# Two-layer block: gated MLP with spatial mixing, then windowed sink attention

A Trainium2 kernel in Tile, and a series of changes to it. Each change is traced through the code, then its result is given.

The first layer computes its large products with a seven-product block scheme: `v_layer`, `uz_layer` and `out_layer` prepare sums of operand blocks, split each into a high and a low `F32R` part, and `mm3` adds three matmuls per pair in PSUM. The second layer projects q, k, v and z with weights that `Weights` loads and splits ahead, and each `Unit` handles one query block of 128: scores, a softmax with a sink, transposes, and values from the current and the previous block. The score tile holds one 128-wide key axis: `copy_predicated` puts previous-block scores where the key index exceeds the query index. DMAs bring rows into rotating buffers of `wpool`, `st` and `op`, the scalar and vector engines split and evacuate, and gpsimd masks and takes powers. Semaphores come from the framework, which orders reads and writes of one tile by the order of the code and makes a new tile of a tag wait for the release of the old one in its slot.

## The inputs

The reference program's inputs, by name, type and shape:

~~~text
x: float32 [1, 1024, 1024]
a_w_in: float32 [1, 1024, 6144]
a_ln_g: float32 [1, 2048]
a_ln_b: float32 [1, 2048]
a_w_s: float32 [1, 8, 128, 128]
a_b_s: float32 [1, 8, 128]
a_w_out: float32 [1, 2048, 1024]
a_pre_g: float32 [1, 1024]
a_post_g: float32 [1, 1024]
kv_norm_g: float32 [1024]
w_k: float32 [1024, 256]
w_v: float32 [1024, 256]
b_w_in: float32 [1, 1024, 2048]
b_sinks: float32 [1, 16]
b_w_out: float32 [1, 1024, 1024]
b_pre_g: float32 [1, 1024]
b_post_g: float32 [1, 1024]
~~~

## The kernel

This version passes the check below. Parts that the changes do not touch are left out, as marked.

~~~python
from contextlib import ExitStack
import concourse.bass as bass
import concourse.tile as tile
from concourse import mybir
from concourse._compat import with_exitstack
F32 = mybir.dt.float32
F32R = mybir.dt.float32r
BF16 = mybir.dt.bfloat16
U32 = mybir.dt.uint32
AF = mybir.ActivationFunctionType
ALU = mybir.AluOpType
P = 128
D = 1024
S = 1024
TH = 512
NH = S // TH
KT = D // P
AW = 2048
CT = AW // P
G = 8
NB = S // P
EPS = 1e-6
G_PRE, G_LNG, G_LNB, G_KV, G_BPRE = 0, 8, 24, 40, 48
N_GAIN = 56
C_ID, C_BIAS, C_MERGE, C_QS = 0, 128, 640, 768
N_CONST = 770
def step(*gens):
    for g in gens:
        next(g, None)
def chain(*gens):
    for g in gens:
        yield from g
def drain(g):
    for _ in g:
        pass
# ... lines 36 to 55 left out
):
    nc = tc.nc
    PS = bass.MemoryType.PSUM
    big = ctx.enter_context(tc.tile_pool(name="big", bufs=1))
    const = ctx.enter_context(tc.tile_pool(name="const", bufs=1))
    wpool = ctx.enter_context(tc.tile_pool(name="wpool", bufs=2))
    st = ctx.enter_context(tc.tile_pool(name="st", bufs=2))
    psum = ctx.enter_context(tc.tile_pool(name="psum", bufs=4, space=PS))
    dram = ctx.enter_context(tc.tile_pool(name="dram", bufs=1, space=bass.MemoryType.DRAM))
    def bank(tag, name):
        return psum.tile([P, 512], F32, tag=tag, name=name)
    h1d = [[dram.tile([P, D], F32, name=f"h1d{h}_{t}") for t in range(4)] for h in range(NH)]
    gn = const.tile([P, N_GAIN], F32, name="gn")
    nc.scalar.dma_start(out=gn, in_=gains)
    ident = const.tile([P, P], F32, name="ident")
    ones = const.tile([P, P], F32, name="ones")
    nc.vector.memset(ones, 1.0)
    small = const.tile([P, 5], F32, name="small")
# ... lines 74 to 76 left out
    def raw_tile(name):
        return wpool.tile([P, 1024], F32, tag="raw", name=f"raw_{name}", bufs=3)
    def wload(src, name):
        raw = raw_tile(name)
        nc.sync.dma_start(out=raw, in_=src)
        return raw
    def split(hi, lo, src):
        nc.scalar.activation(hi, src, AF.Copy)
        nc.vector.tensor_tensor(lo, src, hi.bitcast(F32), ALU.subtract)
    def split_scaled(hi, lo, src, g):
        nc.scalar.activation(hi, src, AF.Copy, scale=g)
        nc.vector.scalar_tensor_tensor(lo, src, g, hi.bitcast(F32), ALU.mult, ALU.subtract)
    class Weights:
        def __init__(self):
            self.order = []
            q, z = ([(wqz[i, m], "q") for m in range(8)] for i in range(2))
            kv = [(wkv[kp], f"kv{kp}") for kp in range(4)]
            self.order += q + kv + z + kv + q + z
            self.order += [(wo_b[gd, cp], "") for gd in range(2) for cp in range(4)]
            self.raw, self.done, self.at = [], [], 0
        def load(self, i):
            while len(self.raw) <= min(i, len(self.order) - 1):
                n = len(self.raw)
                src, kind = self.order[n]
                self.raw.append(wload(src, f"w{n}"))
        def split(self, i):
            while len(self.done) <= min(i, len(self.order) - 1):
                n = len(self.done)
                self.load(n)
                raw, kind = self.raw[n], self.order[n][1]
                hi = wpool.tile([P, 1024], F32R, tag="whi", name=f"whi{n}")
                lo = wpool.tile([P, 1024], F32R, tag="wlo", name=f"wlo{n}")
                halves = [slice(kk * 512, kk * 512 + 512) for kk in range(2)]
                if kind == "q":
                    rv = raw.rearrange("p (k c) -> p k c", k=KT)
                    g = gn[:, G_BPRE:G_BPRE + KT].unsqueeze(2).broadcast_to([P, KT, P])
                    nc.gpsimd.tensor_tensor(rv, rv, g, ALU.mult)
                if kind[:2] == "kv":
                    for kk, cs in enumerate(halves):
                        split_scaled(hi[:, cs], lo[:, cs], raw[:, cs], gain(G_KV, 2 * int(kind[2:]) + kk))
                else:
                    split(hi, lo, raw)
                self.done.append((hi, lo))
        def get(self):
            self.split(self.at)
            self.at += 1
            return self.done[self.at - 1]
        def ahead(self):
            self.split(self.at)
            self.load(self.at + 1)
    def gain(c, k):
        return gn[:, c + k:c + k + 1]
    weights = Weights()
    def wnext():
        w = weights.get()
        weights.ahead()
        return w
    def mm3(out, a_hi, a_lo, b_hi, b_lo, start, stop):
        nc.tensor.matmul(out, lhsT=a_hi, rhs=b_hi, start=start, stop=False, skip_group_check=True)
        nc.tensor.matmul(out, lhsT=a_hi, rhs=b_lo, start=False, stop=False, skip_group_check=True)
        nc.tensor.matmul(out, lhsT=a_lo, rhs=b_hi, start=False, stop=stop, skip_group_check=True)
    def pair(tag, name):
        return (big.tile([P, KT, TH], F32R, tag=tag + "a", name=name + "_hi"),
                big.tile([P, KT, TH], F32R, tag=tag + "b", name=name + "_lo"))
    def rstd(dst, ss, name, n=4):
        nc.vector.tensor_scalar(dst, ss, 1.0 / D, EPS, ALU.mult, ALU.add)
        nc.gpsimd.tensor_tensor(dst, dst, nhalf[:, :n], ALU.pow)
    def sumsq(acc, src, name):
        j = st.tile([P, src.shape[-1]], BF16, tag="junk", name=f"junk_{name}", bufs=1)
        nc.scalar.activation(j, src, AF.Square, accum_out=acc)
    def load_tok(src, name):
        t = st.tile([P, D], F32, tag="xt", name=name)
        nc.sync.dma_start(out=t, in_=src)
        return t
    def xrow(h, t):
        return x[h * TH + t * P:h * TH + (t + 1) * P, :]
    HT = KT // 2
    def add(out, a, b, op, eng=None):
        (eng or nc.vector).tensor_tensor(out, a, b, op)
    def copy(out, a):
        nc.scalar.activation(out, a, AF.Copy)
    def xrow(h, t):
        return x[h * TH + t * P:h * TH + (t + 1) * P, :]
    class Ring:
        def __init__(self, *places):
            self.places, self.at = places, 0
        def take(self, name):
            self.at += 1
            return self.places[(self.at - 1) % len(self.places)](name)
    def raw_of(pool, tag, bufs):
        return lambda name: pool.tile([P, 1024], F32, tag=tag, name=f"{tag}_{name}", bufs=bufs)
    def pair_of(pool, t, bufs):
        return lambda name: [pool.tile([P, 1024], F32R, tag=t + e, name=f"{t}{e}_{name}", bufs=bufs)
                             for e in ("hi", "lo")]
    def split_piece(ring, src, name):
        hi, lo = (t[:, 0:src.shape[-1]] for t in ring.take(name))
        split(hi, lo, src)
        return hi, lo
    def load(t, src):
        nc.sync.dma_start(out=t, in_=src)
        return t
    def sum_tile(name):
        return st.tile([P, 1024], F32, tag="xt", name=name)
    SLOT = {1: "P2a", 2: "P2b", 6: "P0a", 5: "P0b", 7: "P3a", 4: "P3b"}
    T = {}
    def t_alloc(m):
        if m in SLOT:
            t = big.tile([P, 2, HT, TH], F32R, tag=SLOT[m], name=f"T{m}")
            T[m] = (t[:, 0], t[:, 1])
        else:
            T[m] = tuple(big.tile([P, HT, TH], F32R, tag=f"P1_{i}", name=f"T{m}_{i}") for i in range(2))
    rx = [const.tile([P, 4], F32, name=f"rx{h}") for h in range(NH)]
    r1 = [const.tile([P, 4], F32, name=f"r1_{h}") for h in range(NH)]
    mv = const.tile([P, NB, 2], F32, name="mv")
    ve = const.tile([P, NB], F32, name="ve")
    vd = dram.tile([NB, P, AW], F32, name="vd")
    td = {m: dram.tile([8, P, TH], F32, name=f"td{m}") for m in range(1, 8)}
    def x_stats(h, raws):
        ss = const.tile([P, 4], F32, name=f"ssx{h}")
        for t in range(4):
            xs = load(raws.take(f"xs{h}_{t}"), xrow(h, t))
            sumsq(ss[:, t:t + 1], xs, f"x{h}_{t}")
            if t < 3:
                yield
        rstd(rx[h], ss, f"x{h}")
        yield
    bc = const.tile([P, NH, TH], F32, tag="gpost", name="bc")
    def broadcast_rstd():
        for h in range(NH):
            dg = sum_tile(f"dg{h}")[:, 0:512].rearrange("p (a b) -> p a b", a=4)
            for j in range(4):
                nc.vector.tensor_scalar(dg[:, j], ident, rx[h][:, j:j + 1], None, ALU.mult)
            ps = bank("s", f"bc{h}")
            nc.tensor.matmul(ps, lhsT=ones, rhs=dg.rearrange("p a b -> p (a b)"), start=True, stop=True)
            copy(bc[:, h], ps)
    uv_ctx = ExitStack()
    uv = uv_ctx.enter_context(tc.tile_pool(name="uv", bufs=1, reuse_waits="tile"))
    def shared(i, shape, dtype, name):
        return uv.tile(shape, dtype, tag=f"shared{i}", name=name)
    def v_layer(ahead):
        vp_ctx = ExitStack()
        vp = vp_ctx.enter_context(tc.tile_pool(name="vp", bufs=1, reuse_waits="tile"))
# ... lines 219 to 221 left out
        xa = big.tile([P, 2, HT, TH], F32, tag="P3b", name="xa")
        xb = big.tile([P, HT, TH], F32, tag="P1_1", name="xb")
        tch = big.tile([P, HT, TH], F32, tag="P1_0", name="tch")
        sch = None
        def xload(dst, l, j, k0, n):
            src = xT[(l * HT + k0) * P:(l * HT + k0 + n) * P, j * TH:(j + 1) * TH]
            nc.sync.dma_start(out=dst[:, k0:k0 + n], in_=src.rearrange("(k p) t -> p k t", p=P))
        def g(l, k):
            return gain(G_PRE, l * HT + k)
        def x22(u, name):
            r = raws.take(name).rearrange("p (k t) -> p k t", k=2)
            src = xT[(HT + 2 * u) * P:(HT + 2 * u + 2) * P, TH:2 * TH]
            nc.sync.dma_start(out=r, in_=src.rearrange("(k p) t -> p k t", p=P))
            return r
        def t_split(m, u, src):
            ks = slice(2 * u, 2 * u + 2)
            split(T[m][0][:, ks], T[m][1][:, ks], src)
        def t_prep(m, u):
            if u == 0:
                t_alloc(m)
            ks = (2 * u, 2 * u + 1)
            if m in (1, 2):
                l = m - 1
                src = xa[:, 0] if m == 1 else xb
                for k in ks:
                    split_scaled(T[m][0][:, k], T[m][1][:, k], src[:, k], g(l, k))
            elif m == 5:
                for k in ks:
                    nc.scalar.activation(xa[:, 0, k], xa[:, 0, k], AF.Copy, scale=g(0, k))
                    nc.vector.scalar_tensor_tensor(tch[:, k], xa[:, 1, k], g(0, k), xa[:, 0, k],
                                                   ALU.mult, ALU.subtract)
                t_split(m, u, tch[:, ks[0]:ks[0] + 2])
            elif m == 6:
                r = x22(u, f"x22a{u}")
                for i, k in enumerate(ks):
                    nc.vector.scalar_tensor_tensor(tch[:, k], r[:, i], g(1, k), tch[:, k], ALU.mult, ALU.subtract)
                t_split(m, u, tch[:, ks[0]:ks[0] + 2])
            elif m == 7:
                t = xa[:, 0, ks[0]:ks[0] + 2]
                add(t, tch[:, ks[0]:ks[0] + 2], t, ALU.subtract)
                t_split(m, u, t)
            elif m == 4:
                for k in ks:
                    nc.vector.scalar_tensor_tensor(tch[:, k], xb[:, k], g(1, k), tch[:, k], ALU.mult, ALU.subtract)
                t_split(m, u, tch[:, ks[0]:ks[0] + 2])
            else:
                r = x22(u, f"x22c{u}")
                for i, k in enumerate(ks):
                    split_scaled(T[m][0][:, k], T[m][1][:, k], r[:, i], g(1, k))
        def s_prep(Q, m, u):
            def raw(i, n):
                return load(raws.take(f"{Q}{m}{u}_{i}{n}"), wv_in[2 * Q + i, n])
            name = f"{Q}{m}{u}"
            if m in (1, 2, 4):
                return split_piece(pieces, raw(m // 4, u + 2 * (m > 1)), name)
            s = sch[:, 2 * u:2 * u + 2].rearrange("p a b -> p (a b)")
            if m == 5:
                add(s, raw(1, u), raw(1, 2 + u), ALU.add)
            elif m == 6:
                add(s, s, raw(0, u), ALU.subtract)
            elif m == 7:
                s3 = raw(1, 2 + u)
                add(s3, s3, s, ALU.subtract)
                s = s3
            else:
                add(s, raw(0, 2 + u), s, ALU.subtract)
            return split_piece(pieces, s, name)
        stats = vp.tile([P, NB, 4, 6], F32, name="bst")
        def emit(slot_, i, j, t, Q):
            qd = 2 * Q + i
            nc.vector.bn_stats(stats[:, 4 * j + t, qd], slot_)
            nc.scalar.dma_start(out=vd[4 * j + t, :, qd * 512:(qd + 1) * 512], in_=slot_)
        def done(out, src, i, j, t, Q):
            nc.scalar.activation(out, src, AF.Gelu_apprx_tanh, scale=rx[j][:, t:t + 1])
            emit(out, i, j, t, Q)
        ORDER = (1, 2, 5, 6, 7, 4, 3)
        steps = [(Q, m, u) for Q in range(2) for m in ORDER for u in range(2)]
        ready = {}
        def prep(n):
            nonlocal sch
            if n >= len(steps):
                return
            Q, m, u = steps[n]
            if (m, u) == (5, 0):
                sch = big.tile([P, HT, TH], F32, tag="P1_2", name=f"sch{Q}")
            if Q == 0:
                t_prep(m, u)
            ready[n] = s_prep(Q, m, u)
        t_alloc(1)
        xload(xa[:, 0], 0, 0, 0, 1)
        r0 = raws.take("v0")
        load(r0[:, 0:512], wv_in[0, 0][:, 0:512])
        xload(xa[:, 0], 0, 0, 1, 1)
        load(r0[:, 512:1024], wv_in[0, 0][:, 512:1024])
        xload(xa[:, 0], 0, 0, 2, 2)
        p0 = pieces.take("v0")
        for k in range(2):
            cs = slice(k * 512, k * 512 + 512)
            split_scaled(T[1][0][:, k], T[1][1][:, k], xa[:, 0, k], g(0, k))
            split(p0[0][:, cs], p0[1][:, cs], r0[:, cs])
        ready[0] = p0
        r1_ = load(raws.take("v1"), wv_in[0, 1])
        for k in range(2, 4):
            split_scaled(T[1][0][:, k], T[1][1][:, k], xa[:, 0, k], g(0, k))
        ready[1] = split_piece(pieces, r1_, "v1")
        xload(xb, 1, 0, 0, 2)
        prep(2)
        xload(xb, 1, 0, 2, 2)
        side = chain(x_stats(0, raws), x_stats(1, raws))
# ... lines 331 to 333 left out
        for n, (Q, m, u) in enumerate(steps):
# ... lines 335 to 362 left out
            for t in range(4):
# ... lines 364 to 370 left out
                elif m == 6:
                    if t == 0:
                        e6 = big.tile([P, 4, TH], F32, tag="P1_3", name=f"ve6_{Q}")
# ... lines 374 to 399 left out
    def uz_layer():
        w = pair_of(wpool, "w", 2)
        def half_of(i):
            def take(name):
                t = shared(i, [P, 2, 1024], F32R, f"uzhilo{i}_{name}")
                return [t[:, 0], t[:, 1]]
            return take
        pieces = Ring(w, half_of(0), w, half_of(1))
        slots, taken = [], [0]
        def slot():
            taken[0] += 1
            return slots[(taken[0] - 1) % len(slots)]
        quads = [(g, zz) for g in range(G) for zz in range(2)]
        raws, ops, acc = {}, {}, {}
        def fetch(q):
            if q < len(quads):
                g, zz = quads[q]
                raws[q] = [wload(wuz_in[zz, 2 * g + i], f"uz{q}_{i}") for i in range(2)]
        def prep1(q):
            if q >= len(quads):
                return
            r0, r1 = raws[q]
            ops[q] = {}
            hi, lo = split_piece(pieces, r0, f"g1_{q}")
            for i, m in enumerate((1, 2)):
                ops[q][m] = (hi[:, i * 512:(i + 1) * 512], lo[:, i * 512:(i + 1) * 512])
        def prep2(q):
            if q >= len(quads):
                return
            r0, r1 = raws[q]
            a11, a12, a21, a22 = (r[:, i * 512:(i + 1) * 512] for r in (r0, r1) for i in range(2))
            f, f2 = sum_tile(f"f{q}"), sum_tile(f"f2_{q}")
            s2, s1 = f[:, 0:512], f[:, 512:1024]
            s3, s4 = f2[:, 0:512], f2[:, 512:1024]
            add(s1, a21, a22, ALU.add, nc.gpsimd)
            add(s2, s1, a11, ALU.subtract, nc.gpsimd)
            hi, lo = split_piece(pieces, f, f"g2_{q}")
            for i, m in enumerate((6, 5)):
                ops[q][m] = (hi[:, i * 512:(i + 1) * 512], lo[:, i * 512:(i + 1) * 512])
            add(s3, a11, a21, ALU.subtract, nc.gpsimd)
            add(s4, a12, s2, ALU.subtract, nc.gpsimd)
            raws[q] = (f2, a22)
        def prep3(q):
            if q >= len(quads):
                return
            f2, a22 = raws.pop(q)
            hi, lo = split_piece(pieces, f2, f"g3_{q}")
            for i, m in enumerate((7, 3)):
                ops[q][m] = (hi[:, i * 512:(i + 1) * 512], lo[:, i * 512:(i + 1) * 512])
            ops[q][4] = split_piece(pieces, a22, f"g4_{q}")
        def product(q, m, ps, first):
            hi, lo = ops[q][m]
            for k in range(HT):
                cs = slice(k * P, (k + 1) * P)
                mm3(ps, hi[:, cs], lo[:, cs], T[m][0][:, k], T[m][1][:, k], first and k == 0, k == HT - 1)
        def scale(s, j):
            add(s, s, bc[:, j], ALU.mult)
        grp = {}
        def group_consts(g):
            d = grp[g] = {}
            d["vg"] = vg = big.tile([P, NB, 256], F32, tag="P1_2", name=f"vg{g}")
            nc.sync.dma_start(out=vg, in_=vd[:, :, g * 256:(g + 1) * 256].rearrange("n p c -> p n c"))
            d["wc"] = wc = up.tile([P, P], F32, tag="wc", name=f"wc{g}", bufs=2)
            nc.sync.dma_start(out=wc, in_=ws_t[:, g])
            bsb = up.tile([P, P], F32, tag="bsb", name=f"bsb{g}", bufs=1)
# ... lines 465 to 469 left out
            for i in range(2):
                t1 = up.tile([P, P], F32, tag=f"t1{i}", name=f"t1_{g}{i}", bufs=1)
                nc.vector.scalar_tensor_tensor(t1, ps, gain(G_LNB, 2 * g + i), bsb, ALU.mult, ALU.add)
                d["t1"].append(t1)
        def normalise(g):
            vg = grp[g]["vg"]
            for n in range(NB):
                nc.vector.tensor_scalar(vg[:, n], vg[:, n], mv[:, n, 0:1], ve[:, n:n + 1], ALU.subtract, ALU.mult)
# ... lines 478 to 488 left out
        def finish(g, i, j):
            z = grp[g][1][i, j]
            nc.scalar.activation(z, z, AF.Silu)
            add(z, z, grp[g][0][i, j], ALU.mult)
            m = {(0, 0): 1, (1, 0): 2, (1, 1): 3}.get((i, j))
            if m:
                nc.sync.dma_start(out=td[m][g], in_=z)
        def sums(g):
            z = grp[g][1]
            for m, d, a, b in ((5, (0, 1), (0, 1), (0, 0)), (6, (1, 1), (1, 1), (0, 1)),
                               (7, (0, 0), (1, 1), (0, 0)), (4, (1, 0), (1, 0), (1, 1))):
                add(z[d], z[a], z[b], ALU.subtract, nc.gpsimd)
                nc.sync.dma_start(out=td[m][g], in_=z[d])
        def second(q, c):
            a = bank("s", f"ua{q}")
            product(q, 2, a, True)
            add(c[0, 0], c[0, 0], a, ALU.add)
            scale(c[0, 0], 0)
# ... lines 507 to 513 left out
        up = up_ctx.enter_context(tc.tile_pool(name="up", bufs=1, reuse_waits="tile"))
        more = up.tile([P, 6, TH], F32, name="uz_slots")
        four = big.tile([P, 4, TH], F32, tag="P1_3", name="uz_slots4")
# ... lines 517 to 588 left out
    def post_gain(src, name):
        g = const.tile([P, D], F32, tag="gpost", name=name)
        nc.sync.dma_start(out=g, in_=src.partition_broadcast(P))
        return g
    def yo_alloc(tags, name):
        t = [big.tile([P, 2, D], F32, tag=f"P1_{i}", name=f"{name}_{i}") for i in tags]
        return [t[i // 2][:, i % 2] for i in range(4)]
    def load_tok(src, name):
        t = st.tile([P, D], F32, tag="xt", name=name)
        nc.sync.dma_start(out=t, in_=src)
        return t
    def evac_out(yo, ss, ps, t, gd, gp, name):
        cs = slice(gd * 512, gd * 512 + 512)
        sumsq(ss[:, gd, t:t + 1], ps, f"{name}_{gd}_{t}")
        nc.vector.tensor_tensor(yo[:, cs], ps, gp[:, cs], ALU.mult)
    def chain_a(h, yo, ss, xs=None):
        r = const.tile([P, 4], F32, tag="rpa", name=f"rpa{h}")
        nc.vector.tensor_tensor(r, ss[:, 0], ss[:, 1], ALU.add)
        rstd(r, r, f"pa{h}")
        s1 = const.tile([P, 4], F32, tag="s1", name=f"s1_{h}")
        for t in range(4):
            xt = xs[t] if xs else load_tok(xrow(h, t), f"xa{h}_{t}")
            nc.vector.scalar_tensor_tensor(yo[t], yo[t], r[:, t:t + 1], xt, ALU.mult, ALU.add)
            nc.sync.dma_start(out=h1d[h][t], in_=yo[t])
            sumsq(s1[:, t:t + 1], yo[t], f"h1{h}_{t}")
            yield
        rstd(r1[h], s1, f"h1{h}")
        yield
    def norm_h1(h, n, yo=None):
        for t in range(4):
            if yo is None:
                xt = load_tok(h1d[h][t], f"hb{h}_{t}")
                src = xt
            else:
                xt = st.tile([P, D], F32, tag="xt", name=f"hb{h}_{t}")
                src = yo[t]
            nc.vector.tensor_scalar(xt, src, r1[h][:, t:t + 1], None, ALU.mult)
            yield
            for kq in range(2):
                ps = bank("s", f"nt{h}_{t}_{kq}").rearrange("p (k t) -> p k t", k=4)
                for k in range(4):
                    c = (kq * 4 + k) * P
                    nc.tensor.transpose(ps[:, k], xt[:, c:c + P], ident)
                sl = (slice(None), slice(kq * 4, kq * 4 + 4), slice(t * P, (t + 1) * P))
                split(n[0][sl], n[1][sl], ps)
            yield
    def out_layer():
        op_ctx = ExitStack()
        op = op_ctx.enter_context(tc.tile_pool(name="op", bufs=1, reuse_waits="tile"))
        gp = post_gain(a_post, "gpa")
        sch = op.tile([P, 8, TH], F32, name="scho")
        hl = [big.tile([P, 4, 1024], F32R, tag=t, name=f"ohilo{t}") for t in ("P0a", "P0b")]
        more = [big.tile([P, 4, 1024], F32, tag=t, name=f"oraw{t}") for t in ("P2a", "P2b")]
        w, raw = pair_of(wpool, "w", 2), raw_of(wpool, "raw", 3)
        def at(t, i, n):
            return lambda name: [t[:, j] for j in range(i, i + n)] if n > 1 else t[:, i]
        t_raws = Ring(*[at(more[0], i, 1) for i in range(4)])
        s_raws = Ring(raw, raw, raw, *[at(more[1], i, 1) for i in range(4)])
        t_pieces = Ring(at(hl[0], 0, 2), at(hl[0], 2, 2), at(hl[1], 0, 2))
        s_pieces = Ring(w, at(hl[1], 2, 2), w)
        tmps = Ring(raw_of(op, "tmp", 2))
        def t_prep(m, u):
            t = t_raws.take(f"t{m}{u}")
            load(t.rearrange("p (a b) -> p a b", a=2), td[m][2 * u:2 * u + 2].rearrange("a p b -> p a b"))
            return split_piece(t_pieces, t, f"t{m}{u}")
        def fetch(dst, u, i, l):
            src = wo_a[i, 2 * u:2 * u + 2, :, l * 512:(l + 1) * 512]
            return load(dst.rearrange("p (c d) -> p c d", c=2), src.rearrange("c p d -> p c d"))
        def s_view(u):
            return sch[:, 2 * u:2 * u + 2].rearrange("p a b -> p (a b)")
        def s_prep(m, u):
            i, l = {1: (0, 0), 2: (0, 1), 3: (0, 1), 5: (0, 0), 6: (0, 0)}.get(m, (1, 1))
            r = s_raws.take(f"o{m}{u}")
            fetch(r, u, i, l)
            s = s_view(u)
            if m == 6:
                add(s, s, r, ALU.subtract, nc.gpsimd)
            elif m == 7:
                d = tmps.take(f"o{m}{u}")
                add(d, r, s, ALU.subtract, nc.gpsimd)
                s = d
            elif m == 5:
                d = tmps.take(f"o{m}{u}")
                add(d, s, r, ALU.add)
                s = d
            elif m == 3:
                add(s, r, s, ALU.subtract)
            else:
                s = r
            if m == 2:
                a22 = s_raws.take(f"o1_{u}")
                fetch(a22, u, 1, 1)
                add(s_view(u), s_view(u), a22, ALU.add, nc.gpsimd)
            return split_piece(s_pieces, s, f"s{m}{u}")
        steps = [(m, u) for m in (1, 2, 6, 7, 4, 5, 3) for u in range(4)]
        ready = {}
        def prep(n):
            if n < len(steps):
                ready[n] = (t_prep(*steps[n]), s_prep(*steps[n]))
        yo = [None, None]
        ss = [const.tile([P, 2, 4], F32, name=f"ssa{h}") for h in range(2)]
        side = iter(())
        half = [slice(0, 512), slice(512, 1024)]
        def done(t, i, j, dst):
            sumsq(ss[j][:, i, t:t + 1], dst, f"oa{i}{j}_{t}")
            add(dst, dst, gp[:, half[i]], ALU.mult)
        prep(0)
        prep(1)
        for u in range(4):
            fetch(s_view(u), u, 1, 0)
        for n, (m, u) in enumerate(steps):
            if (m, u) == (4, 0):
                xs = [load(op.tile([P, D], F32, tag="xo", name=f"xo{t}", bufs=2) if t > 1 else
                           st.tile([P, D], F32, tag="xt", name=f"xo{t}"), xrow(0, t)) for t in range(4)]
            if u == 0:
                if m == 1:
                    bank_b = [bank("s", f"ob_{t}") for t in range(4)]
                elif m in (2, 5):
                    bank_c = [bank("mm", f"oc{m}_{t}") for t in range(4)]
            ps = bank_b if m in (1, 6, 7, 4) else bank_c
            (thi, tlo), (shi, slo) = ready.pop(n)
            for kk in range(2):
                cs = slice(kk * 512, kk * 512 + 512)
                k = 2 * u + kk
                for t in range(4):
                    ts_ = slice(kk * 512 + t * P, kk * 512 + (t + 1) * P)
                    mm3(ps[t], thi[:, ts_], tlo[:, ts_], shi[:, cs], slo[:, cs],
                        m in (1, 2, 5) and k == 0, k == 7)
                step(side)
            prep(n + 2)
            if u < 3:
                continue
            for t in range(4):
                if m == 1:
                    if t == 0:
                        yo[0] = yo_alloc((0, 1), "yoa0")
                    copy(yo[0][t][:, half[0]], ps[t])
                elif m == 2:
                    dst = yo[0][t][:, half[0]]
                    add(dst, dst, ps[t], ALU.add)
                    done(t, 0, 0, dst)
# ... lines 730 to 735 left out
                elif m == 4:
                    evac_out(yo[0][t], ss[0], ps[t], t, 1, gp, "oa10")
                elif m == 5:
                    dst = yo[1][t][:, half[1]]
                    add(dst, dst, ps[t], ALU.add)
                    done(t, 1, 1, dst)
                else:
                    dst = yo[1][t][:, half[0]]
                    add(dst, dst, ps[t], ALU.add)
                    done(t, 0, 1, dst)
            if m == 4:
                n0 = pair("P3", "n0")
                side = chain(chain_a(0, yo[0], ss[0], xs), iter(range(2)), norm_h1(0, n0, yo[0]))
        drain(side)
        op_ctx.close()
        return n0, yo[1], ss[1]
    warm = bank("s", "warm")
    for _ in range(8):
        nc.tensor.matmul(warm[:, 0:P], lhsT=ones, rhs=ones, start=True, stop=True)
    nc.scalar.dma_start(out=ident, in_=consts[:, C_ID:C_ID + P])
    uz = uz_layer()
    v_layer(uz)
    drain(uz)
    uv_ctx.close()
    n0, yo, ss = out_layer()
    bp = ctx.enter_context(tc.tile_pool(name="bp", bufs=1))
    bias = bp.tile([P, 4, P], F32, name="bias")
    nc.sync.dma_start(out=bias.rearrange("p a b -> p (a b)"), in_=consts[:, C_BIAS:C_BIAS + 512])
    mrg = bp.tile([P, P], F32, name="mrg")
    nc.sync.dma_start(out=mrg, in_=consts[:, C_MERGE:C_MERGE + P])
    neg = bp.tile([P, P], F32, name="neg")
    nc.vector.memset(neg, -1e30)
    kh = [bp.tile([P, 2, S], F32R, name=f"kh{i}") for i in range(2)]
    kl = bp.tile([P, 2, S], F32R, name="kl")
    qsc = bp.tile([P, 2], F32, name="qsc")
    nc.sync.dma_start(out=qsc, in_=consts[:, C_QS:C_QS + 2])
    snk = bp.tile([P, 4, 4], F32, name="snk")
    nc.sync.dma_start(out=snk.rearrange("p a b -> p (a b)"), in_=sinks.partition_broadcast(P))
    nc.vector.tensor_scalar(snk, snk, -1.0, None, ALU.mult)
    half = [slice(0, 64), slice(64, P)]
    vt = big.tile([P, NB, 256], F32, tag="P1_1", name="vt")
    def qz_tile(h, which, m, n):
        hi, lo = wnext()
        ps = bank("mm", f"qz{h}_{which}_{m}")
        for k in range(KT):
            cs = slice(k * P, (k + 1) * P)
            mm3(ps, hi[:, cs], lo[:, cs], n[0][:, k], n[1][:, k], k == 0, k == KT - 1)
            if k % 2 == 1 and k < KT - 1:
                yield
        return ps
# ... lines 786 to 795 left out
    def z_phase(h, n, z, m0, m1):
        for m in range(m0, m1):
            ps = yield from qz_tile(h, 1, m, n)
            zt = z[m // 4]
            nc.scalar.activation(zt[:, m % 4], ps, AF.Copy)
            if m % 2 == 1:
                zs = zt[:, m % 4 - 1:m % 4 + 1]
                nc.scalar.activation(zs, zs, AF.Silu)
            yield
    def kv_phase(h, n):
        pk = [bank("mm", f"pk{h}_{i}") for i in range(2)]
        pv = [bank("mm", f"pv{h}_{i}") for i in range(2)]
        for kp in range(4):
            hi, lo = wnext()
            for kk in range(2):
# ... lines 811 to 818 left out
                for t4 in range(4):
                    ts_ = slice(t4 * P, (t4 + 1) * P)
                    mm3(pv[t4 // 2][:, (t4 % 2) * 256:(t4 % 2) * 256 + 256], nh[:, ts_], nl[:, ts_],
                        hi[:, vs], lo[:, vs], k == 0 and t4 % 2 == 0, k == KT - 1 and t4 % 2 == 1)
                yield
        hs = slice(h * TH, (h + 1) * TH)
        for i in range(2):
            for par in range(2):
                rw, ot = half[par], half[1 - par]
                nc.scalar.activation(kh[par][rw, i, hs], pk[i][rw], AF.Copy)
                nc.scalar.activation(kh[par][ot, i, hs], pk[i][rw], AF.Copy)
                nc.vector.tensor_tensor(kl[rw, i, hs], pk[i][rw], kh[par][rw, i, hs].bitcast(F32), ALU.subtract)
            nc.vector.tensor_copy(vt[:, h * 4 + 2 * i:h * 4 + 2 * i + 2].rearrange("p a b -> p (a b)"), pv[i])
    class Unit:
        def __init__(self, b, p, gp, q, z):
            self.b, self.p, self.gp, self.q, self.z = b, p, gp, q, z
            self.id = f"{b}_{p}_{gp}"
        def scores(self):
            b, p, gp, q = self.b, self.p, self.gp, self.q
            bs_ = slice((b % 4) * P, (b % 4 + 1) * P)
            w0 = 0 if b > 0 else P
            pr = bp.tile([P, 4, P + 1], F32, tag="pr", name=f"pr{self.id}", bufs=2)
            mx = bp.tile([P, 2, 2], F32, tag="mx", name=f"mx{self.id}", bufs=2)
# ... lines 842 to 852 left out
            for g in range(2):
                m = p * 4 + gp * 2 + g
                for par in range(2):
                    rw = half[par]
                    nc.tensor.matmul(pss[par][:, g, w0:256], lhsT=q[par][rw, m, bs_], rhs=kl[rw, p, ks],
                                     start=False, stop=g == 1, skip_group_check=True)
            for par in range(2):
                ps = pss[par]
                c = ps[:, :, P:256]
                nc.vector.copy_predicated(c, mrg.bitcast(U32).unsqueeze(1).broadcast_to([P, 2, P]),
                                          ps[:, :, 0:P] if b > 0 else neg.unsqueeze(1).broadcast_to([P, 2, P]))
                kv = 2 * p + par
                for g in range(2):
                    gg = 2 * gp + g
                    nc.vector.tensor_tensor_reduce(pr[:, 2 * par + g, 0:P], c[:, g], bias[:, gg], -(4.0 ** -kv),
                                                   snk[:, kv, gg:gg + 1], ALU.add, ALU.min, mx[:, par, g:g + 1])
            dn = bp.tile([P, 2, 2], F32, tag="dn", name=f"dn{self.id}", bufs=2)
            for i in range(4):
                nc.scalar.activation(pr[:, i], pr[:, i], AF.Exp, bias=mx[:, i // 2, i % 2:i % 2 + 1], scale=-1.0,
                                     accum_out=dn[:, i // 2, i % 2:i % 2 + 1])
            self.pr, self.dn = pr, dn
        def normalise(self):
            dn, pv = self.dn, self.pr[:, :, 0:P]
            nc.vector.reciprocal(dn, dn)
            nc.vector.tensor_tensor(pv, pv, dn.rearrange("p a b -> p (a b)").unsqueeze(2).broadcast_to([P, 4, P]),
                                    ALU.mult)
        def transposes(self):
            pt = bank("s", f"pt{self.id}")
            for i in range(4):
                nc.tensor.transpose(pt[:, i * P:(i + 1) * P], self.pr[:, i, 0:P], ident)
            ptv = pt.rearrange("p (a b) -> p a b", a=4)
            self.pc = pc = bp.tile([P, 4, P], F32, tag="pc", name=f"pc{self.id}")
            nc.scalar.activation(pc, ptv, AF.Copy)
            if self.b > 0:
                self.pp = bp.tile([P, 4, P], F32, tag="pp", name=f"pp{self.id}")
                nc.gpsimd.affine_select(self.pp, pc, [[0, 4], [-1, P]], ALU.is_ge, 0.0, base=-1, channel_multiplier=1)
            nc.gpsimd.affine_select(pc, pc, [[0, 4], [1, P]], ALU.is_ge, 0.0, base=0, channel_multiplier=-1)
        def values(self):
            b, p, gp, q, z = self.b, self.p, self.gp, self.q, self.z
            bs_ = slice((b % 4) * P, (b % 4 + 1) * P)
            o = bank("s", f"o{self.id}")
            for par in range(2):
                kv = 2 * p + par
                rw = slice(par * 64, par * 64 + 64)
                gs = slice(2 * par, 2 * par + 2)
                vs = slice(kv * 64, kv * 64 + 64)
                nc.tensor.matmul(o[rw, 0:256], lhsT=vt[:, b, vs],
                                 rhs=self.pc[:, gs].rearrange("p a b -> p (a b)"), start=True, stop=b == 0)
                if b > 0:
                    nc.tensor.matmul(o[rw, 0:256], lhsT=vt[:, b - 1, vs],
                                     rhs=self.pp[:, gs].rearrange("p a b -> p (a b)"), start=False, stop=True)
            ms = slice(p * 4 + gp * 2, p * 4 + gp * 2 + 2)
            yt = bp.tile([P, 2, P], F32, tag="pp", name=f"yt{self.id}")
            nc.vector.tensor_tensor(yt, o[:, 0:256].rearrange("p (a b) -> p a b", a=2),
                                    z[p][:, gp * 2:gp * 2 + 2, bs_], ALU.mult)
            split(q[0][:, ms, bs_], q[1][:, ms, bs_], yt)
    def attn(h, q, z, fill, total, late=0):
        taken = [0, 0]
        n = 30 if late else 36
        def more():
            taken[0] += 1
            while taken[1] < min(total, total * taken[0] / n) + late * max(0, taken[0] - n):
                taken[1] += 1
                step(fill)
# ... lines 917 to 928 left out
    def out_b0(y, yo, gp):
        ss = const.tile([P, 2, 4], F32, tag="ss", name="ssb0")
        for gd in range(2):
            ps = [bank("mm", f"ob0_{gd}_{t}") for t in range(4)]
            for cp in range(4):
                hi, lo = wnext()
                for j in range(2):
                    m = 2 * cp + j
                    cs = slice(j * 512, j * 512 + 512)
                    for t in range(4):
                        ts_ = slice(t * P, (t + 1) * P)
                        mm3(ps[t], y[0][:, m, ts_], y[1][:, m, ts_], hi[:, cs], lo[:, cs], m == 0, m == 7)
                        if t == 1:
                            yield
                    yield
            for t in range(4):
                evac_out(yo[t], ss, ps[t], t, gd, gp, "ob0")
        return ss
    def final(h, t, yo, ss):
        er = const.tile([P, 2], F32, tag="ef", name=f"ef{h}_{t}", bufs=2)
        e, r = er[:, 0:1], er[:, 1:2]
        nc.vector.tensor_scalar(e, ss[:, 0, t:t + 1], 1.0 / D, EPS, ALU.mult, ALU.add)
        nc.vector.tensor_scalar(r, ss[:, 1, t:t + 1], 1.0 / D, e, ALU.mult, ALU.add)
        nc.gpsimd.tensor_tensor(r, r, nhalf[:, 0:1], ALU.pow)
        xt = load_tok(h1d[h][t], f"hf{h}_{t}")
        for i in range(2):
            cs = slice(i * 512, i * 512 + 512)
            nc.vector.scalar_tensor_tensor(yo[:, cs], yo[:, cs], r, xt[:, cs], ALU.mult, ALU.add)
            if (h, t) == (1, 3) or i == 1:
                cs = cs if (h, t) == (1, 3) else slice(0, D)
                nc.sync.dma_start(out=out[h * TH + t * P:h * TH + (t + 1) * P, cs], in_=yo[:, cs])
    def out_b1(y, yo, gp, ss0, yo0):
        ss = const.tile([P, 2, 4], F32, tag="ss", name="ssb1")
        for gd in range(2):
            w = pair("P2" if gd == 0 else "P0", f"wob{gd}")
            wv = [a.rearrange("p (c j) d -> p c j d", j=2) for a in w]
            for cp in range(4):
                raw = wload(wo_b[gd, cp], f"ob1_{gd}_{cp}").rearrange("p (j d) -> p j d", j=2)
                split(wv[0][:, cp], wv[1][:, cp], raw)
            for t in range(4):
                ps = bank("mm", f"ob1_{gd}_{t}")
                ts_ = slice(t * P, (t + 1) * P)
                for m in range(8):
                    mm3(ps, y[0][:, m, ts_], y[1][:, m, ts_], w[0][:, m], w[1][:, m], m == 0, m == 7)
                    if m % 2 == 1 and m < 7:
                        yield
                evac_out(yo[t], ss, ps, t, gd, gp, "ob1")
                if gd == 0:
                    final(0, t, yo0[t], ss0)
                else:
                    final(1, t, yo[t], ss)
                yield
    side = chain_a(1, yo, ss)
    q0 = pair("P0", "q0")
    main = q_phase(0, n0, q0)
# ... lines 984 to 986 left out
    drain(side)
    gp = post_gain(b_post, "gpb")
    drain(kv_phase(0, n0))
    n1 = pair("P2", "n1")
    z0, z1 = ([big.tile([P, 4, TH], F32, tag=f"P1_{2 * i}", name=f"z{h}_{i}") for i in range(2)]
# ... lines 992 to 1000 left out
    def tail():
        yo = yo_alloc((3, 0), "yb0")
        ss = yield from out_b0(q0, yo, gp)
        yield from out_b1(q1, yo_alloc((1, 2), "yb1"), gp, ss, yo)
# ... lines 1005 to 1007 left out
def _layouts(i):
    import numpy as np
    def c(a):
        return np.ascontiguousarray(a)
# ... lines 1012 to 1024 left out
    wob = wob.reshape(4, 2, P, 2, 512).transpose(3, 0, 2, 1, 4).reshape(2, 4, P, 1024)
    r = np.arange(P)[:, None]
    j = np.arange(P)[None, :]
    dist = np.where(j <= r, r - j, r - j + P).astype(f)
    slopes = np.array([2.0 ** (-8.0 * (h + 1) / 16) for h in range(4)], f)
    cst = np.zeros((P, N_CONST), f)
    cst[:, C_ID:C_ID + P] = np.eye(P, dtype=f)
    cst[:, C_BIAS:C_BIAS + 512] = (-slopes[None, :, None] * dist[:, None, :]).reshape(P, 512)
    cst[:, C_MERGE:C_MERGE + P] = (j > r).astype(f)
    for p in range(2):
        cst[0:64, C_QS + p] = 0.125 * 4.0 ** (2 * p)
        cst[64:P, C_QS + p] = 0.125 * 4.0 ** (2 * p + 1)
    return {
        "x": c(i["x"][0]), "xT": c(i["x"][0].T), "wv_in": c(v), "wuz_in": c(uz), "wo_a": c(wo),
        "gains": c(gains), "a_post": c(i["a_post_g"][0]), "b_post": c(i["b_post_g"][0]),
        "ws_t": c(wst), "bs": c(i["a_b_s"][0].reshape(-1)), "wkv": c(kv), "wqz": c(qz), "wo_b": c(wob),
        "sinks": c(i["b_sinks"][0]), "consts": cst,
    }
def kernel(**inputs):
# ... lines 1044 to 1050 left out
    for name, a in _layouts({k: _np.asarray(v) for k, v in inputs.items()}).items():
        arrays[f"in_{name}_dram"] = a
        args.append(nc.dram_tensor(f"in_{name}_dram", a.shape, _mybir.dt.from_np(a.dtype), kind="ExternalInput").ap())
    args.append(nc.dram_tensor("out_0_dram", (S, D), F32, kind="ExternalOutput").ap())
# ... lines 1055 to 1059 left out
~~~

## The check

Each version is built for the chip and then run in the instruction-level simulator with its race detector on. The run must end, and the outputs must be finite and agree with the reference within bounds. A version can fail by a data race (a PSUM bank conflict among them), a semaphore race, a deadlock, NaN or inf, wrong values, a read of memory that it has not written, or a refusal by the build. The simulator fills memory that was never written with NaN and refuses most reads of bytes that still belong to an earlier tile. Tile gives a tile its slot at its first write; tiles of one tag take their slots in the order in which the code first writes them, while other ready work may be reordered; a deadlock over slots is found when the kernel is built.

## Change 1, to the kernel above

~~~diff
--- before.py
+++ after.py
@@ -864,11 +864,13 @@
                 kv = 2 * p + par
                 for g in range(2):
                     gg = 2 * gp + g
-                    nc.vector.tensor_tensor_reduce(pr[:, 2 * par + g, 0:P], c[:, g], bias[:, gg], -(4.0 ** -kv),
-                                                   snk[:, kv, gg:gg + 1], ALU.add, ALU.min, mx[:, par, g:g + 1])
+                    nc.vector.tensor_tensor_reduce(pr[:, 2 * par + g, 0:P], c[:, g], bias[:, gg], 4.0 ** -kv,
+                                                   snk[:, kv, gg:gg + 1], ALU.add, ALU.max, mx[:, par, g:g + 1])
+            nm = bp.tile([P, 2, 2], F32, tag="nm", name=f"nm{self.id}", bufs=2)
             dn = bp.tile([P, 2, 2], F32, tag="dn", name=f"dn{self.id}", bufs=2)
+            nc.vector.tensor_scalar(nm, mx, -1.0, None, ALU.mult)
             for i in range(4):
-                nc.scalar.activation(pr[:, i], pr[:, i], AF.Exp, bias=mx[:, i // 2, i % 2:i % 2 + 1], scale=-1.0,
+                nc.scalar.activation(pr[:, i], pr[:, i], AF.Exp, bias=nm[:, i // 2, i % 2:i % 2 + 1],
                                      accum_out=dn[:, i // 2, i % 2:i % 2 + 1])
             self.pr, self.dn = pr, dn
         def normalise(self):
~~~

The change computes the softmax shift as a running maximum of positively scaled scores, negates it into a new tile `nm`, and lets `Exp` take `nm` as bias without `scale=-1.0`. Two things are to be checked: whether `nm` holds the negated final `mx` of its own unit when each `Exp` reads it, and whether the sink values in `snk` carry the sign that the new maximum and `Exp` expect.

Each `scores` call makes `mx` and `nm` as new tiles with `bufs=2`. For each `par` and `g`, one `tensor_tensor_reduce` writes one of the four columns `mx[:, par, g:g + 1]`. `nc.vector.tensor_scalar(nm, mx, -1.0, None, ALU.mult)` stands after both loops and reads all four, and the four `Exp` index `nm` as `mx` is indexed. So `nm` is the negated final `mx` of its own unit, and the first place holds.

`pr` is `[P, 4, P + 1]`. The reduction writes columns `0:P`, while each `Exp` reads all of `pr[:, i]`, column P included, and sums it into `dn`. No hunk touches what fills that column, so its value v is unchanged. The kernel above took exp(-v + mx) from it, which is the sink's term only for v = -sink.

The changed `Exp` takes exp(v + nm), so the exponent is -sink - max instead of sink - max. The line `nc.vector.tensor_scalar(snk, snk, -1.0, None, ALU.mult)` also stays, so the maximum starts from -sink. `dn` then holds the wrong sink term, and every row that `normalise` divides by it is wrong wherever the sink is not 0, query 0 with its single key included.

Verdict: it gives wrong values.

Result: the version gave wrong values.

~~~text
output 0 (1, 1024, 1024): relative error 7.521e-02 (under 2e-2 is asked for); farthest at (0, 0, 484): 2.2262110710144043 for 3.5399010181427
~~~

## Change 2, to the kernel above

~~~diff
--- before.py
+++ after.py
@@ -22,8 +22,8 @@
 EPS = 1e-6
 G_PRE, G_LNG, G_LNB, G_KV, G_BPRE = 0, 8, 24, 40, 48
 N_GAIN = 56
-C_ID, C_BIAS, C_MERGE, C_QS = 0, 128, 640, 768
-N_CONST = 770
+C_ID, C_BIAS, C_MERGE, C_PREV, C_QS = 0, 128, 640, 768, 896
+N_CONST = 898
 def step(*gens):
     for g in gens:
         next(g, None)
@@ -317,8 +317,11 @@
         p0 = pieces.take("v0")
         for k in range(2):
             cs = slice(k * 512, k * 512 + 512)
-            split_scaled(T[1][0][:, k], T[1][1][:, k], xa[:, 0, k], g(0, k))
-            split(p0[0][:, cs], p0[1][:, cs], r0[:, cs])
+            nc.scalar.activation(T[1][0][:, k], xa[:, 0, k], AF.Copy, scale=g(0, k))
+            nc.vector.tensor_copy(p0[0][:, cs], r0[:, cs])
+            nc.vector.scalar_tensor_tensor(T[1][1][:, k], xa[:, 0, k], g(0, k), T[1][0][:, k].bitcast(F32),
+                                           ALU.mult, ALU.subtract)
+            nc.vector.tensor_tensor(p0[1][:, cs], r0[:, cs], p0[0][:, cs].bitcast(F32), ALU.subtract)
         ready[0] = p0
         r1_ = load(raws.take("v1"), wv_in[0, 1])
         for k in range(2, 4):
@@ -763,6 +766,8 @@
     nc.sync.dma_start(out=bias.rearrange("p a b -> p (a b)"), in_=consts[:, C_BIAS:C_BIAS + 512])
     mrg = bp.tile([P, P], F32, name="mrg")
     nc.sync.dma_start(out=mrg, in_=consts[:, C_MERGE:C_MERGE + P])
+    mprev = bp.tile([P, P], F32, name="mprev")
+    nc.sync.dma_start(out=mprev, in_=consts[:, C_PREV:C_PREV + P])
     neg = bp.tile([P, P], F32, name="neg")
     nc.vector.memset(neg, -1e30)
     kh = [bp.tile([P, 2, S], F32R, name=f"kh{i}") for i in range(2)]
@@ -771,7 +776,6 @@
     nc.sync.dma_start(out=qsc, in_=consts[:, C_QS:C_QS + 2])
     snk = bp.tile([P, 4, 4], F32, name="snk")
     nc.sync.dma_start(out=snk.rearrange("p a b -> p (a b)"), in_=sinks.partition_broadcast(P))
-    nc.vector.tensor_scalar(snk, snk, -1.0, None, ALU.mult)
     half = [slice(0, 64), slice(64, P)]
     vt = big.tile([P, NB, 256], F32, tag="P1_1", name="vt")
     def qz_tile(h, which, m, n):
@@ -864,11 +868,13 @@
                 kv = 2 * p + par
                 for g in range(2):
                     gg = 2 * gp + g
-                    nc.vector.tensor_tensor_reduce(pr[:, 2 * par + g, 0:P], c[:, g], bias[:, gg], -(4.0 ** -kv),
-                                                   snk[:, kv, gg:gg + 1], ALU.add, ALU.min, mx[:, par, g:g + 1])
+                    nc.vector.tensor_tensor_reduce(pr[:, 2 * par + g, 0:P], c[:, g], bias[:, gg], 4.0 ** -kv,
+                                                   snk[:, kv, gg:gg + 1], ALU.add, ALU.max, mx[:, par, g:g + 1])
+            nm = bp.tile([P, 2, 2], F32, tag="nm", name=f"nm{self.id}", bufs=2)
             dn = bp.tile([P, 2, 2], F32, tag="dn", name=f"dn{self.id}", bufs=2)
+            nc.vector.tensor_scalar(nm, mx, -1.0, None, ALU.mult)
             for i in range(4):
-                nc.scalar.activation(pr[:, i], pr[:, i], AF.Exp, bias=mx[:, i // 2, i % 2:i % 2 + 1], scale=-1.0,
+                nc.scalar.activation(pr[:, i], pr[:, i], AF.Exp, bias=nm[:, i // 2, i % 2:i % 2 + 1],
                                      accum_out=dn[:, i // 2, i % 2:i % 2 + 1])
             self.pr, self.dn = pr, dn
         def normalise(self):
@@ -883,10 +889,10 @@
             ptv = pt.rearrange("p (a b) -> p a b", a=4)
             self.pc = pc = bp.tile([P, 4, P], F32, tag="pc", name=f"pc{self.id}")
             nc.scalar.activation(pc, ptv, AF.Copy)
+            nc.gpsimd.affine_select(pc, pc, [[0, 4], [1, P]], ALU.is_ge, 0.0, base=0, channel_multiplier=-1)
             if self.b > 0:
                 self.pp = bp.tile([P, 4, P], F32, tag="pp", name=f"pp{self.id}")
-                nc.gpsimd.affine_select(self.pp, pc, [[0, 4], [-1, P]], ALU.is_ge, 0.0, base=-1, channel_multiplier=1)
-            nc.gpsimd.affine_select(pc, pc, [[0, 4], [1, P]], ALU.is_ge, 0.0, base=0, channel_multiplier=-1)
+                nc.vector.tensor_tensor(self.pp, ptv, mprev.unsqueeze(1).broadcast_to([P, 4, P]), ALU.mult)
         def values(self):
             b, p, gp, q, z = self.b, self.p, self.gp, self.q, self.z
             bs_ = slice((b % 4) * P, (b % 4 + 1) * P)
@@ -944,19 +950,23 @@
             for t in range(4):
                 evac_out(yo[t], ss, ps[t], t, gd, gp, "ob0")
         return ss
-    def final(h, t, yo, ss):
+    def final_rstd(h, t, ss):
         er = const.tile([P, 2], F32, tag="ef", name=f"ef{h}_{t}", bufs=2)
         e, r = er[:, 0:1], er[:, 1:2]
         nc.vector.tensor_scalar(e, ss[:, 0, t:t + 1], 1.0 / D, EPS, ALU.mult, ALU.add)
         nc.vector.tensor_scalar(r, ss[:, 1, t:t + 1], 1.0 / D, e, ALU.mult, ALU.add)
         nc.gpsimd.tensor_tensor(r, r, nhalf[:, 0:1], ALU.pow)
+        return r
+    def final(h, t, yo, ss, r=None):
+        r = final_rstd(h, t, ss) if r is None else r
         xt = load_tok(h1d[h][t], f"hf{h}_{t}")
         for i in range(2):
             cs = slice(i * 512, i * 512 + 512)
             nc.vector.scalar_tensor_tensor(yo[:, cs], yo[:, cs], r, xt[:, cs], ALU.mult, ALU.add)
             if (h, t) == (1, 3) or i == 1:
                 cs = cs if (h, t) == (1, 3) else slice(0, D)
-                nc.sync.dma_start(out=out[h * TH + t * P:h * TH + (t + 1) * P, cs], in_=yo[:, cs])
+                (nc.scalar if (h, t, i) == (1, 3, 1) else nc.sync).dma_start(
+                    out=out[h * TH + t * P:h * TH + (t + 1) * P, cs], in_=yo[:, cs])
     def out_b1(y, yo, gp, ss0, yo0):
         ss = const.tile([P, 2, 4], F32, tag="ss", name="ssb1")
         for gd in range(2):
@@ -972,11 +982,17 @@
                     mm3(ps, y[0][:, m, ts_], y[1][:, m, ts_], w[0][:, m], w[1][:, m], m == 0, m == 7)
                     if m % 2 == 1 and m < 7:
                         yield
-                evac_out(yo[t], ss, ps, t, gd, gp, "ob1")
+                r = None
+                if (gd, t) == (1, 3):
+                    sumsq(ss[:, gd, t:t + 1], ps, "ob1_last")
+                    r = final_rstd(1, t, ss)
+                    nc.vector.tensor_tensor(yo[t][:, 512:1024], ps, gp[:, 512:1024], ALU.mult)
+                else:
+                    evac_out(yo[t], ss, ps, t, gd, gp, "ob1")
                 if gd == 0:
                     final(0, t, yo0[t], ss0)
                 else:
-                    final(1, t, yo[t], ss)
+                    final(1, t, yo[t], ss, r)
                 yield
     side = chain_a(1, yo, ss)
     q0 = pair("P0", "q0")
@@ -1031,6 +1047,7 @@
     cst[:, C_ID:C_ID + P] = np.eye(P, dtype=f)
     cst[:, C_BIAS:C_BIAS + 512] = (-slopes[None, :, None] * dist[:, None, :]).reshape(P, 512)
     cst[:, C_MERGE:C_MERGE + P] = (j > r).astype(f)
+    cst[:, C_PREV:C_PREV + P] = (r > j).astype(f)
     for p in range(2):
         cst[0:64, C_QS + p] = 0.125 * 4.0 ** (2 * p)
         cst[64:P, C_QS + p] = 0.125 * 4.0 ** (2 * p + 1)
~~~

The change uses positive scores and sinks in the softmax, masks `pp` with a constant `mprev`, moves some opening splits to the vector engine, and reorders the last output tile. Two things are to be checked: whether `snk`, `mx` and `nm` share one sign convention up to `Exp`, and whether `mprev`, loaded from `C_PREV`, selects from `ptv` exactly the previous-block keys the old `affine_select` kept.

`snk` is loaded from `sinks` and no longer multiplied by -1.0, so what is read from it is +sink. Column P of `pr` is filled in left-out lines; it must have held -sink for the old `Exp`, and `snk`, the one printed tile loaded from `sinks`, held that value, so it now gives +sink there too. `tensor_tensor_reduce` scales by `4.0 ** -kv` and folds with `ALU.max` from `snk`, so `pr` holds s and `mx` holds max(sink, s). `nm` is -`mx`, computed after all four columns are written, and `Exp` without `scale` gives exp(s - max). Masked scores near -1e30 go to 0. Scale, fold, sink and exponent have all changed sign together.

`pt` holds transposes, so its partition is the key p and its column the query q. The old select kept -1 + p - q >= 0, which is p > q. `cst[:, C_PREV:C_PREV + P] = (r > j)` is 1 on exactly those elements and 0 elsewhere. It fills columns 768 to 895, after `C_MERGE` ends at 767, and `C_QS` follows at 896 and 897 of 898.

`pp` now reads `ptv`, not `pc`, so masking `pc` first takes nothing from it. Only `ptv` is a PSUM input of that multiply. In the last output tile, `final_rstd` follows the `sumsq` that completes its `ss` column.

Verdict: it passes the check.

Result: the version passed the check.

## Change 3, on top of change 2

~~~diff
--- before.py
+++ after.py
@@ -123,7 +123,7 @@
             return self.done[self.at - 1]
         def ahead(self):
             self.split(self.at)
-            self.load(self.at + 1)
+            self.load(self.at + 2)
     def gain(c, k):
         return gn[:, c + k:c + k + 1]
     weights = Weights()
@@ -434,13 +434,14 @@
             f, f2 = sum_tile(f"f{q}"), sum_tile(f"f2_{q}")
             s2, s1 = f[:, 0:512], f[:, 512:1024]
             s3, s4 = f2[:, 0:512], f2[:, 512:1024]
-            add(s1, a21, a22, ALU.add, nc.gpsimd)
-            add(s2, s1, a11, ALU.subtract, nc.gpsimd)
+            eng = nc.gpsimd if q else nc.vector
+            add(s1, a21, a22, ALU.add, eng)
+            add(s2, s1, a11, ALU.subtract, eng)
             hi, lo = split_piece(pieces, f, f"g2_{q}")
             for i, m in enumerate((6, 5)):
                 ops[q][m] = (hi[:, i * 512:(i + 1) * 512], lo[:, i * 512:(i + 1) * 512])
-            add(s3, a11, a21, ALU.subtract, nc.gpsimd)
-            add(s4, a12, s2, ALU.subtract, nc.gpsimd)
+            add(s3, a11, a21, ALU.subtract, eng)
+            add(s4, a12, s2, ALU.subtract, eng)
             raws[q] = (f2, a22)
         def prep3(q):
             if q >= len(quads):
@@ -646,10 +647,11 @@
         def at(t, i, n):
             return lambda name: [t[:, j] for j in range(i, i + n)] if n > 1 else t[:, i]
         t_raws = Ring(*[at(more[0], i, 1) for i in range(4)])
-        s_raws = Ring(raw, raw, raw, *[at(more[1], i, 1) for i in range(4)])
+        own = [at(more[1], i, 1) for i in range(4)]
+        extra = raw_of(op, "tmp", 2)
+        s_raws = Ring(*(([raw] * 3 + own + [extra] * 2) * 2 + own + [raw] * 3 + [extra] * 2 + [raw] * 1 + own))
         t_pieces = Ring(at(hl[0], 0, 2), at(hl[0], 2, 2), at(hl[1], 0, 2))
-        s_pieces = Ring(w, at(hl[1], 2, 2), w)
-        tmps = Ring(raw_of(op, "tmp", 2))
+        s_pieces = Ring(at(hl[1], 2, 2), w, w)
         def t_prep(m, u):
             t = t_raws.take(f"t{m}{u}")
             load(t.rearrange("p (a b) -> p a b", a=2), td[m][2 * u:2 * u + 2].rearrange("a p b -> p a b"))
@@ -659,21 +661,20 @@
             return load(dst.rearrange("p (c d) -> p c d", c=2), src.rearrange("c p d -> p c d"))
         def s_view(u):
             return sch[:, 2 * u:2 * u + 2].rearrange("p a b -> p (a b)")
-        def s_prep(m, u):
+        summed = {}
+        def s_sum(m, u):
             i, l = {1: (0, 0), 2: (0, 1), 3: (0, 1), 5: (0, 0), 6: (0, 0)}.get(m, (1, 1))
             r = s_raws.take(f"o{m}{u}")
             fetch(r, u, i, l)
             s = s_view(u)
             if m == 6:
-                add(s, s, r, ALU.subtract, nc.gpsimd)
+                add(s, s, r, ALU.subtract)
             elif m == 7:
-                d = tmps.take(f"o{m}{u}")
-                add(d, r, s, ALU.subtract, nc.gpsimd)
-                s = d
+                add(r, r, s, ALU.subtract)
+                s = r
             elif m == 5:
-                d = tmps.take(f"o{m}{u}")
-                add(d, s, r, ALU.add)
-                s = d
+                add(r, s, r, ALU.add)
+                s = r
             elif m == 3:
                 add(s, r, s, ALU.subtract)
             else:
@@ -681,13 +682,18 @@
             if m == 2:
                 a22 = s_raws.take(f"o1_{u}")
                 fetch(a22, u, 1, 1)
-                add(s_view(u), s_view(u), a22, ALU.add, nc.gpsimd)
-            return split_piece(s_pieces, s, f"s{m}{u}")
+                add(s_view(u), s_view(u), a22, ALU.add)
+            summed[m, u] = s
+        def s_prep(m, u):
+            return split_piece(s_pieces, summed.pop((m, u)), f"s{m}{u}")
         steps = [(m, u) for m in (1, 2, 6, 7, 4, 5, 3) for u in range(4)]
         ready = {}
         def prep(n):
             if n < len(steps):
                 ready[n] = (t_prep(*steps[n]), s_prep(*steps[n]))
+            if n + LEAD < len(steps):
+                s_sum(*steps[n + LEAD])
+        LEAD = 3
         yo = [None, None]
         ss = [const.tile([P, 2, 4], F32, name=f"ssa{h}") for h in range(2)]
         side = iter(())
@@ -695,11 +701,16 @@
         def done(t, i, j, dst):
             sumsq(ss[j][:, i, t:t + 1], dst, f"oa{i}{j}_{t}")
             add(dst, dst, gp[:, half[i]], ALU.mult)
+        for n in range(2):
+            s_sum(*steps[n])
+        s_sum(*steps[2])
         prep(0)
         prep(1)
         for u in range(4):
             fetch(s_view(u), u, 1, 0)
         for n, (m, u) in enumerate(steps):
+            if n == len(steps) - 2:
+                weights.load(2)
             if (m, u) == (4, 0):
                 xs = [load(op.tile([P, D], F32, tag="xo", name=f"xo{t}", bufs=2) if t > 1 else
                            st.tile([P, D], F32, tag="xt", name=f"xo{t}"), xrow(0, t)) for t in range(4)]
@@ -718,8 +729,8 @@
                     mm3(ps[t], thi[:, ts_], tlo[:, ts_], shi[:, cs], slo[:, cs],
                         m in (1, 2, 5) and k == 0, k == 7)
                 step(side)
-            prep(n + 2)
             if u < 3:
+                prep(n + 2)
                 continue
             for t in range(4):
                 if m == 1:
@@ -746,6 +757,7 @@
                     dst = yo[1][t][:, half[0]]
                     add(dst, dst, ps[t], ALU.add)
                     done(t, 0, 1, dst)
+            prep(n + 2)
             if m == 4:
                 n0 = pair("P3", "n0")
                 side = chain(chain_a(0, yo[0], ss[0], xs), iter(range(2)), norm_h1(0, n0, yo[0]))
@@ -753,7 +765,7 @@
         op_ctx.close()
         return n0, yo[1], ss[1]
     warm = bank("s", "warm")
-    for _ in range(8):
+    for _ in range(11):
         nc.tensor.matmul(warm[:, 0:P], lhsT=ones, rhs=ones, start=True, stop=True)
     nc.scalar.dma_start(out=ident, in_=consts[:, C_ID:C_ID + P])
     uz = uz_layer()
~~~

The change runs operand fetches and sums in `out_layer` three steps ahead through `s_sum`, reworks the `s_raws` and `s_pieces` rings, loads weights earlier, and moves some additions to the vector engine. Two things are to be checked: whether each buffer `s_raws` hands out has had its last read before it is refilled, and whether each `s_view(u)` has been fetched before `s_sum` first adds to it.

`s_raws` has 32 places, and 28 steps plus four `a22` fetches take 32, so the ring runs once. Its `own` slices refill late: the first serves takes 3, 12, 18 and 28. Take 3 is `(1, 3)`, split in `prep(3)`, and take 12 is fetched in `prep(5)`. Take 12 is used up inside its own `s_sum`. Take 18 is `(7, 2)`, split in `prep(14)`, and take 28 is fetched in `prep(21)`. The other three slices are also read out before each refill. `raw` and `extra` places make new tiles that wait for their slots. The first place holds.

`sch` is a new tile of `op`. With `LEAD = 3`, `prep(0)` calls `s_sum` on `steps[3]`, which is `(1, 3)` and leaves `sch` alone. `prep(1)` calls it on `steps[4]`, which is `(2, 0)`, and for `m == 2` that runs `add(s_view(u), s_view(u), a22, ALU.add)` on `s_view(0)`.

The loop `fetch(s_view(u), u, 1, 0)` stands after `prep(1)`. The add therefore reads part of `sch` before any write. `op` opens after `uv_ctx.close()` and reuses such bytes, which still belong to an earlier tile, so the read is refused. A chip is harmed too: the fetch afterwards overwrites the sum, so `a22` is lost for u = 0.

Verdict: it reads memory that it has not written, or goes out of bounds.

Result: the version read memory that it had not written, or went out of bounds.

~~~text
RuntimeError: Attempt to read data for sbuf tensor scho_3837 (id: 350) accessed memory that's potentially conflicting with
  - uzhilo0_g2_15_3628 (line 215, id: 345)
~~~

## Change 4, to the kernel above

~~~diff
--- before.py
+++ after.py
@@ -763,7 +763,7 @@
     nc.sync.dma_start(out=bias.rearrange("p a b -> p (a b)"), in_=consts[:, C_BIAS:C_BIAS + 512])
     mrg = bp.tile([P, P], F32, name="mrg")
     nc.sync.dma_start(out=mrg, in_=consts[:, C_MERGE:C_MERGE + P])
-    neg = bp.tile([P, P], F32, name="neg")
+    neg = bp.tile([P, 1], F32, name="neg")
     nc.vector.memset(neg, -1e30)
     kh = [bp.tile([P, 2, S], F32R, name=f"kh{i}") for i in range(2)]
     kl = bp.tile([P, 2, S], F32R, name="kl")
@@ -774,6 +774,10 @@
     nc.vector.tensor_scalar(snk, snk, -1.0, None, ALU.mult)
     half = [slice(0, 64), slice(64, P)]
     vt = big.tile([P, NB, 256], F32, tag="P1_1", name="vt")
+    vt8 = bp.tile([P, 256], F32, name="vt8")
+    nc.vector.memset(vt[half[1], 0], 0.0)
+    def vrows(sh, i, cs):
+        return vt[half[sh], i, cs] if i < NB else vt8[half[sh], cs]
     def qz_tile(h, which, m, n):
         hi, lo = wnext()
         ps = bank("mm", f"qz{h}_{which}_{m}")
@@ -828,7 +832,15 @@
                 nc.scalar.activation(kh[par][rw, i, hs], pk[i][rw], AF.Copy)
                 nc.scalar.activation(kh[par][ot, i, hs], pk[i][rw], AF.Copy)
                 nc.vector.tensor_tensor(kl[rw, i, hs], pk[i][rw], kh[par][rw, i, hs].bitcast(F32), ALU.subtract)
-            nc.vector.tensor_copy(vt[:, h * 4 + 2 * i:h * 4 + 2 * i + 2].rearrange("p a b -> p (a b)"), pv[i])
+            b = h * 4 + 2 * i
+            pvv = pv[i].rearrange("p (a b) -> p a b", a=2)
+            lo, up = half
+            nc.scalar.activation(vt[lo, b:b + 2], pvv[lo], AF.Copy)
+            if b + 2 < NB:
+                nc.vector.tensor_copy(vt[up, b + 1:b + 3], pvv[up])
+            else:
+                nc.vector.tensor_copy(vt[up, b + 1], pvv[up, 0])
+                nc.vector.tensor_copy(vt8[up], pvv[up, 1])
     class Unit:
         def __init__(self, b, p, gp, q, z):
             self.b, self.p, self.gp, self.q, self.z = b, p, gp, q, z
@@ -883,26 +895,34 @@
             ptv = pt.rearrange("p (a b) -> p a b", a=4)
             self.pc = pc = bp.tile([P, 4, P], F32, tag="pc", name=f"pc{self.id}")
             nc.scalar.activation(pc, ptv, AF.Copy)
-            if self.b > 0:
-                self.pp = bp.tile([P, 4, P], F32, tag="pp", name=f"pp{self.id}")
-                nc.gpsimd.affine_select(self.pp, pc, [[0, 4], [-1, P]], ALU.is_ge, 0.0, base=-1, channel_multiplier=1)
-            nc.gpsimd.affine_select(pc, pc, [[0, 4], [1, P]], ALU.is_ge, 0.0, base=0, channel_multiplier=-1)
+            self.pm = pm = bp.tile([P, 4, 64], F32, tag="pm", name=f"pm{self.id}")
+            for sh in range(2):
+                rw = half[sh]
+                d = pc[rw, :, rw]
+                sg = 1 - 2 * sh
+                if sh or self.b > 0:
+                    nc.gpsimd.affine_select(pm[rw], d, [[0, 4], [-sg, 64]], ALU.is_gt if sh == 0 else ALU.is_ge,
+                                            0.0, base=0, channel_multiplier=sg)
+                nc.gpsimd.affine_select(d, d, [[0, 4], [sg, 64]], ALU.is_ge if sh == 0 else ALU.is_gt,
+                                        0.0, base=0, channel_multiplier=-sg)
         def values(self):
             b, p, gp, q, z = self.b, self.p, self.gp, self.q, self.z
             bs_ = slice((b % 4) * P, (b % 4 + 1) * P)
             o = bank("s", f"o{self.id}")
+            cols = [slice((2 * p + par) * 64, (2 * p + par) * 64 + 64) for par in range(2)]
+            gs = [slice(2 * par, 2 * par + 2) for par in range(2)]
             for par in range(2):
-                kv = 2 * p + par
-                rw = slice(par * 64, par * 64 + 64)
-                gs = slice(2 * par, 2 * par + 2)
-                vs = slice(kv * 64, kv * 64 + 64)
-                nc.tensor.matmul(o[rw, 0:256], lhsT=vt[:, b, vs],
-                                 rhs=self.pc[:, gs].rearrange("p a b -> p (a b)"), start=True, stop=b == 0)
-                if b > 0:
-                    nc.tensor.matmul(o[rw, 0:256], lhsT=vt[:, b - 1, vs],
-                                     rhs=self.pp[:, gs].rearrange("p a b -> p (a b)"), start=False, stop=True)
+                nc.tensor.matmul(o[half[par], 0:256], lhsT=vt[:, b, cols[par]],
+                                 rhs=self.pc[:, gs[par]].rearrange("p a b -> p (a b)"),
+                                 start=True, stop=False, skip_group_check=True)
+            for par in range(2):
+                for sh in range(0 if b > 0 else 1, 2):
+                    ov = o[half[par], 0:256].rearrange("p (a b) -> p a b", a=2)
+                    nc.tensor.matmul(ov[:, :, half[sh]], lhsT=vrows(sh, b + 2 * sh - 1, cols[par]),
+                                     rhs=self.pm[half[sh], gs[par]],
+                                     start=False, stop=sh == 1, skip_group_check=True)
             ms = slice(p * 4 + gp * 2, p * 4 + gp * 2 + 2)
-            yt = bp.tile([P, 2, P], F32, tag="pp", name=f"yt{self.id}")
+            yt = bp.tile([P, 2, P], F32, tag="yt", name=f"yt{self.id}")
             nc.vector.tensor_tensor(yt, o[:, 0:256].rearrange("p (a b) -> p a b", a=2),
                                     z[p][:, gp * 2:gp * 2 + 2, bs_], ALU.mult)
             split(q[0][:, ms, bs_], q[1][:, ms, bs_], yt)
~~~

The change stores the upper half of each value block one index later in `vt`, with `vt8` for the last, and replaces `pp` by 64-wide diagonal corrections in `pm`. Two things are to be checked: whether the `affine_select` masks, paired with the `vt` and `vt8` rows, count each key once against its own block, and whether each `start=False` matmul adds to columns its `half[par]` `start=True` matmul wrote.

`vt[:, b]` now holds block b in its lower half and block b - 1 in its upper half. For `sh = 0` the selects send key > query to `pm` and the rest to `d`; for `sh = 1` they send query >= key to `pm` and the rest to `d`. The tests are complementary, so each key counts once, and `vrows(0, b - 1)` and `vrows(1, b + 1)` give `pm` the other block. The first place holds.

Each `start=True` matmul writes all 256 columns of `o[half[par], 0:256]`. The corrections address 2 × 64 of them, so they add to written columns.

What decides is the order of the corrections. For b > 0 and `par = 0`, `sh = 0` has its stationary operand on partitions 0-63 of `vt` and `sh = 1` on 64-127 of `vt` or `vt8`, both 64 wide: two row tiles of one mode, both writing partitions 0-63 of one bank. The Trainium skill's page "TensorE: Matmul & The Clock Gate" states that distinct row groups run concurrently, and "PSUM — Partial Sum Buffer" that such writes to one bank and quadrant collide, and that PSUM is to be guarded by bank and quadrant, not by address. No line makes PE wait between them, so these 128-column writes race, on the chip too.

Verdict: it fails with a data race.

Result: the version failed with a data race.

~~~text
PsumBankConflict: PSUM bank conflict (core 0): PE WRITE(o1_0_0_5881) and the earlier PE WRITE(o1_0_0_5881) both use PSUM bank 1, partitions 0-31, and nothing orders them: the earlier instruction is PE instruction #3402 and engine PE is only synchronized with PE instructions through #3366. PSUM collision: two Tensor Engine matmuls from different row tiles (stationary operands at SBUF partitions 0 and 64, tiling mode 64x64) write the same PSUM bank quadrant (partitions 0-63 and 0-63) without ordering. The PE array runs different row tiles of one tiling mode concurrently; on trn2 this is NRT error 1004 (PSUM_COLLISION) at 4 or more fp32 columns per matmul and silently wrong sums at 1-2 columns. Order the two with a semaphore wait, or put them on different banks. (neuron-cc's scheduler fences such pairs, in a pass concourse does not run; Tile serializes the accesses to each PSUM bank.)
[cut]
~~~
